# A change to a kernel

A Trainium2 kernel in raw Bass. Each change is traced through the code before it is run; then its result is given, and at the end why.

## The inputs

From the reference program:

~~~python
D_MODEL = 1024
BATCH = 1
SEQ = 256
DEPTH = 2
N_MIXERS = 2
N_ATTN_LAYERS = (DEPTH + 1) // 2
N_HGRN_LAYERS = DEPTH // 2
DILATED_GROUPS = ((128, 1), (512, 4), (2048, 16))
N_GROUPS = len(DILATED_GROUPS)
ATTN_HEADS = 8
ATTN_HEAD_DIM = D_MODEL // ATTN_HEADS
ATTN_WIDTH = ATTN_HEADS * ATTN_HEAD_DIM
NUM_BUCKETS = 32
MAX_DISTANCE = 2048
HGRN_HEADS = 8
HGRN_KDIM = 128
HGRN_VDIM = D_MODEL // HGRN_HEADS
HGRN_FWD = HGRN_HEADS * HGRN_KDIM
HGRN_CHUNK = 64
FFN_HIDDEN = ((8 * D_MODEL // 3 + 255) // 256) * 256
RMS_EPS = 1e-6
kernel_name = "hybrid_dilated_attn_hgrn2_swiglu_adaln"
_drawn_inputs = setup_inputs
def setup_inputs(seed: int = 0) -> dict:
    key = jax.random.key(seed)
    ks = jax.random.split(key, 20)
    f32 = jnp.float32
    def nrm(k, shape, fan_in, mult=1.0):
        return jax.random.normal(k, shape, f32) * (mult * fan_in ** -0.5)
    def gain(k, shape):
        return 1.0 + 0.05 * jax.random.normal(k, shape, f32)
    return {
        "x": jax.random.normal(ks[0], (BATCH, SEQ, D_MODEL), f32),
        "c": jax.random.normal(ks[1], (BATCH, D_MODEL), f32),
        "rel_bias": 0.5 * jax.random.normal(ks[2], (NUM_BUCKETS, N_GROUPS * ATTN_HEADS), f32),
        "ada_w": nrm(ks[3], (DEPTH, D_MODEL, 6 * D_MODEL), D_MODEL, 0.5),
        "ada_b": 0.02 * jax.random.normal(ks[4], (DEPTH, 6 * D_MODEL), f32),
        "norm_mix": gain(ks[5], (DEPTH, D_MODEL)),
        "norm_ffn": gain(ks[6], (DEPTH, D_MODEL)),
        "attn_w_qkv": nrm(ks[7], (N_ATTN_LAYERS, D_MODEL, N_GROUPS * 3 * ATTN_WIDTH), D_MODEL),
        "attn_w_out": nrm(ks[8], (N_ATTN_LAYERS, ATTN_WIDTH, D_MODEL), ATTN_WIDTH),
        "attn_q_gain": gain(ks[9], (N_ATTN_LAYERS, N_GROUPS, ATTN_HEAD_DIM)),
        "attn_k_gain": gain(ks[10], (N_ATTN_LAYERS, N_GROUPS, ATTN_HEAD_DIM)),
        "hgrn_w_in": nrm(ks[11], (N_HGRN_LAYERS, D_MODEL, 2 * HGRN_FWD + 2 * D_MODEL), D_MODEL),
        "hgrn_w_out": nrm(ks[12], (N_HGRN_LAYERS, D_MODEL, D_MODEL), D_MODEL),
        "hgrn_gnorm": gain(ks[13], (N_HGRN_LAYERS, HGRN_VDIM)),
        "hgrn_lower_bounds": jax.random.normal(ks[14], (DEPTH, HGRN_FWD), f32),
        "ffn_w1": nrm(ks[15], (DEPTH, D_MODEL, FFN_HIDDEN), D_MODEL),
        "ffn_w3": nrm(ks[16], (DEPTH, D_MODEL, FFN_HIDDEN), D_MODEL),
        "ffn_w2": nrm(ks[17], (DEPTH, FFN_HIDDEN, D_MODEL), FFN_HIDDEN),
    }
def setup_inputs(seed=0):
    import zlib
    import numpy as np
    out = dict(_drawn_inputs(seed))
    spreads = {}
    factors = {'norm_mix': 4.039,
     'attn_q_gain': 8.0,
     'attn_k_gain': 8.0,
     'hgrn_gnorm': 5.375,
     'hgrn_lower_bounds': 3.429,
     'norm_ffn': 3.932}
    for name, (base, spread) in spreads.items():
        noise = np.random.default_rng([zlib.crc32(name.encode()), seed]).standard_normal(out[name].shape)
        drawn = base * np.exp(spread * noise) if base else spread * noise
        out[name] = __import__('jax').numpy.asarray(drawn.astype(out[name].dtype))
    for name, factor in factors.items():
        out[name] = (out[name] * factor).astype(out[name].dtype)
    return out
~~~

## The kernel

This version passes the check below. Parts that the changes do not touch are left out, as marked.

~~~python
from contextlib import ExitStack
import numpy as np
import concourse.bass as bass
from concourse import mybir
ALU = mybir.AluOpType
ACT = mybir.ActivationFunctionType
AX_X = mybir.AxisListType.X
F32 = mybir.dt.float32
F32R = mybir.dt.float32r
I32 = mybir.dt.int32
P = 128
SEQ = 256
D = 1024
KC = D // P
T = SEQ // P
HEADS = 8
GROUPS = ((128, 1), (512, 4), (2048, 16))
NG = len(GROUPS)
BUCKETS = 32
# ... lines 20 to 29 left out
PAIRS = HEADS // 2
QU = 9
ADA_COLS = D
FIRST = 8
# ... lines 34 to 39 stand in the diff
M_FFN0 = M_OUT0 + 4
M_IN = M_FFN0 + 3 * NF
# ... lines 42 to 57 left out
    rows = np.zeros((NG, NG * HEADS), np.float32)
# ... lines 59 to 62 left out
    masks = [np.eye(P, dtype=np.int32)]
# ... lines 64 to 68 left out
    return np.concatenate(masks, axis=1)
def gh(level):
    return 1 << (level - 1)
def hybrid_trunk(nc, a, out):
    TABLE = 2 * P + P - 1
    GH = NG * HEADS
    with ExitStack() as ctx:
        def sb(name, shape, dt=F32):
            return ctx.enter_context(nc.sbuf_tensor(name, shape, dt))
        def sem(name):
            return ctx.enter_context(nc.semaphore(name))
        bank = [ctx.enter_context(nc.psum_tensor(f"bank{i}", [P, 512], F32)) for i in range(8)]
# ... lines 81 to 83 left out
        ada_w = sb("ada_w", [P, ADA_RING, ADA_COLS])
        acc = sb("acc", [P, 2, ADA_COLS])
        x = sb("x", [P, T, D])
        hT_hi = sb("hT_hi", [P, KC, SEQ], F32R)
        hT_lo = sb("hT_lo", [P, KC, SEQ], F32R)
        oT_hi = sb("oT_hi", [P, KC, SEQ], F32R)
        oT_lo = sb("oT_lo", [P, KC, SEQ], F32R)
        gate = sb("gate", [P, 2, D])
# ... lines 92 to 97 stand in the diff
        mod_b = sb("mod_b", [P, 2, 2, KC])
        lb = sb("lb", [P, 2, KC])
        lbd = sb("lbd", [P, KC])
        small = sb("small", [P, 64])
# ... lines 102 to 104 left out
        def part(at, shape):
            v = arena[:, at:at + int(np.prod(shape))]
            if len(shape) > 1:
                names = "abcd"[:len(shape)]
                v = v.rearrange(f"p ({' '.join(names)}) -> p {' '.join(names)}",
                                **{k: n for k, n in zip(names, shape)})
# ... lines 111 to 117 stand in the diff
        qkn = part(9216, [2, T * 512])
        prob = part(11264, [768])
        probT = part(12032, [768])
        bias = part(12800, [2, NG, SEQ])
        rel3 = qkn[0:NG * BUCKETS + NG, 0, 0:GH]
        tabw = qkn[0:NG * BUCKETS + NG, 0, 64:64 + TABLE]
        tabT = qkn[0:GH, 0, 512:512 + TABLE]
# ... lines 125 to 137 left out
        masks = sb("masks", [P, (LEVELS + 1) * P // 2], I32)
        def hidT(v, n):
            return v[:, 2 * (n % 2):2 * (n % 2) + 2, :]
        scratch = nc.dram_tensor("bias_rows", (GH, TABLE), F32, kind="Internal").ap()
        raw_in = [sem(f"raw_in{i}") for i in range(RAW)]
# ... lines 143 to 155 stand in the diff
            yres_t y_first newton
            r_nat r_tr r_tev r_fg r_k r_ln r_G r_D r_E r_q r_mm r_A r_zero r_X r_o r_oev r_osq r_ored r_oln r_orstd
# ... lines 158 to 160 left out
        def cols_of(w, c0, n, k0, nk):
            return w.rearrange("(k p) n -> p k n", p=P)[:, k0:k0 + nk, c0:c0 + n]
# ... lines 163 to 168 stand in the diff
                    return [(cols_of(w, col(2, 2), 256, 0, 8), 8, 0, 256)]
# ... lines 170 to 172 left out
            if M_IN <= m < M_OUT1:
                c, j = divmod(m - M_IN, 2)
                first = [1024, 0, 2048, 1536, 512, 2560, 3072, 3584][c]
# ... lines 176 to 192 left out
        def hidden_after(r):
            kind, j = ffn_step(r)
# ... lines 195 to 199 left out
        def load_bias(sp, h):
            if h >= 2:
                sp.wait_ge(s["att_nm"], 2 * (h - 1))
            skewed = bass.AP(scratch.tensor, h * TABLE, [[1, P], [HEADS * TABLE, NG], [1, SEQ]])
# ... lines 204 to 209 stand in the diff
                sp.dma_start(rows[r0:r0 + nr, :], src).then_inc(s["rows_in"], 16)
            for g in range(NG):
                sp.wait_ge(s["pool_setup"], 4)
                sp.dma_start(rel3[g * BUCKETS:(g + 1) * BUCKETS, g * HEADS:(g + 1) * HEADS],
                             a["rel_bias"][:, g * HEADS:(g + 1) * HEADS]).then_inc(s["rel_in"], 16)
# ... lines 215 to 234 stand in the diff
            for t in range(T):
                sp.wait_ge(s["res"], 4 * 3 + 2 * (t + 1))
                sp.dma_start(out[0, t * P:(t + 1) * P, :], x[:, t]).then_inc(s["out_done"], 16)
            sp.wait_ge(s["out_done"], 16 * T)
        @block.gpsimd
        def _(pool):
            pool.memset(ident[:], 0.0).then_inc(s["pool_setup"], 1)
# ... lines 242 to 265 stand in the diff
                pool.dma_start(ada_w[:, n % ADA_RING], a["ada_w"][layer, k * P:(k + 1) * P, b * ADA_COLS:(b + 1) * ADA_COLS]
# ... lines 267 to 284 left out
            for half in range(2):
                for level in range(1, LEVELS + 1):
# ... lines 287 to 297 stand in the diff
            return J - 1 if J > LATE else J
        def probs(J):
            return (part(9216, [384]), part(9600, [384])) if second(J) else (prob, probT)
# ... lines 301 to 308 left out
        def _(pe):
# ... lines 310 to 327 left out
            def norm_t(q, t):
# ... lines 329 to 331 left out
                for g in range(2):
                    for k in range(4):
                        c = (4 * g + k) * P
                        mm = nc.tensor.transpose(bank[4 + 2 * t + g][:, k * P:(k + 1) * P], xn[:, t, c:c + P], ident[:])
                    mm.then_inc(s["xn_tr"], 1)
            def first_units(q, m, dst):
                for t in range(T):
                    for j in range(2):
                        if q and (t, j) == (0, 1):
                            norm_t(q, 1)
                        pe.wait_ge(s["xn_lo"], 4 * q + 2 * t + j + 1)
                        unit(m + j, hT_hi, hT_lo, 4, 4 * j, 512, dst, j == 0, j == 1, tiles=(t,))
# ... lines 344 to 352 stand in the diff
                src = acc[:, blk % 2, :]
                if kind == "row":
                    mm = nc.tensor.matmul(bank[b][:], ones[:], src[:, half:half + 512], start=True, stop=True)
                else:
                    for j in range(kind):
# ... lines 358 to 393 stand in the diff
                pr, hh, qt = J // 4, J // 2 % 2, 1 - J % 2
                pe.wait_ge(s["qk_tev"], 6 * (pr + 1))
# ... lines 396 to 400 left out
                for g in range(NG):
                    dst = score_bank(J)[:, g * w:(g + 1) * w] if (g + 1) * w <= 512 else bank[5][:, 0:w]
# ... lines 403 to 414 left out
            def att_values(J):
# ... lines 416 to 427 left out
                mm.then_inc(s["att_pv"], 1)
            def qkv_extra(m):
                pr, j = divmod(m, QU)
                if pr >= 1:
# ... lines 432 to 434 left out
                    if j % 2 == 0 and j > 0:
# ... lines 436 to 447 stand in the diff
            Y = [[bank[0], bank[1]], [bank[2], bank[3]]]
            def out_tile(v, t):
                unit(M_OUT0 + v, oT_hi, oT_lo, 2, 2 * v, 512, Y, v == 0, False, tiles=(t,))
            pe.wait_ge(s["v_ev"], 2 * PAIRS)
            pe.wait_ge(s["qk_norm"], 3 * PAIRS)
# ... lines 453 to 616 left out
        def _(act):
            count = {}
            def copy(dst, src):
                return nc.scalar.activation(dst, src, ACT.Copy)
            def round_unit(m):
                if m >= UNITS:
                    return
                act.wait_ge(raw_in[m % RAW], need[m])
                if m >= SPL:
                    act.wait_ge(s["pe_unit"], m - SPL + 1)
                copy(whi[:, m % SPL, :], raw[:, m % RAW, :]).then_inc(s["rounded"], 1)
            def ada_row(r):
                blk, _, half = TASKS[r]
                layer, what = divmod(blk, ADA_BLOCKS)
                act.wait_ge(s["ada_red"], r + 1)
                dst = late_gate if (layer, what) == (1, 5) else gate[:, what // 5, :]
                copy(dst[:, half:half + 512], bank[7][:]).then_inc(s["ada_ev"], 1)
            def rsqrt(dst, src, ln_sem, out_sem, n, scale):
                nc.scalar.activation(dst, src, ACT.Ln, bias=eps[:, 0:1], scale=scale).then_inc(s[ln_sem], 1)
                act.wait_ge(s[ln_sem], n + 1)
                nc.scalar.activation(dst, dst, ACT.Exp, scale=-0.5).then_inc(s[out_sem], 1)
            def norm_stats(q, t):
                if q:
# ... lines 640 to 646 stand in the diff
                nc.scalar.activation(junk, x[:, t], ACT.Square, accum_out=small[:, t:t + 1]
                                     ).then_inc(s["xn_ssq"], 1)
                act.wait_ge(s["xn_ssq"], 2 * q + t + 1)
                rsqrt(small[:, 2 + t:3 + t], small[:, t:t + 1], "xn_ln", "xn_rstd", 2 * q + t, 1.0 / D)
            def norm_round(q, t):
# ... lines 652 to 687 stand in the diff
            def qk_rsqrt(n):
                act.wait_ge(s["qk_red"], n + 1)
                if n:
                    act.wait_ge(s["qk_norm"], n)
                rsqrt(small[:, 16:24], small[:, 8:16], "qk_ln", "qk_rstd", n, 1.0 / P)
            def qk_evac(n, which):
                pr, g = divmod(n, 3)
                act.wait_ge(s["qk_tr"], 2 * n + which + 1)
# ... lines 696 to 702 stand in the diff
                                     ).then_inc(s["qk_tev"], 1)
            def v_evac(pr, c):
                n = 5 * pr + 3 + c
# ... lines 706 to 712 stand in the diff
                i.then_inc(s["v_ev"], 1)
            def att_exp(J):
# ... lines 715 to 717 left out
                nc.scalar.activation(pr_, pr_, ACT.Exp, bias=stat(J, 2), accum_out=stat(J, 3)).then_inc(s["att_p"], 1)
# ... lines 719 to 728 left out
            def att_out(J):
                h, qt = J // 2, 1 - J % 2
                act.wait_ge(s["att_pv"], J + 1)
# ... lines 732 to 741 stand in the diff
                        att_out(J - 1)
                    if j % 2 == 0 and j < 8:
# ... lines 744 to 757 stand in the diff
            att_exp(LATE)
# ... lines 759 to 816 left out
            def rec_out(half):
# ... lines 818 to 822 left out
                for t in range(T):
                    copy(rV[:, t, half * 512:(half + 1) * 512], bank[6 + t][:]).then_inc(s["r_oev"], 1)
# ... lines 825 to 828 left out
            def rec_out_round(half, t):
                act.wait_ge(s["r_otr"], 2 * half + t + 1)
                nc.scalar.activation(oT_hi[:, 4 * half:4 * half + 4, t * P:(t + 1) * P],
                                     bank[6 + t][:].rearrange("p (h t) -> p h t", t=P), ACT.Copy,
                                     scale=cols[:, GNORM0:GNORM0 + 1]).then_inc(s["r_ohi"], 1)
            def rec_transposed(n):
# ... lines 835 to 840 stand in the diff
                i.then_inc(s["r_tev"], 1)
# ... lines 842 to 899 left out
        def _(dve):
            def fp(v):
                return v.bitcast(F32)
            def split_unit(m):
                if m >= UNITS:
                    return
                dve.wait_ge(s["rounded"], m + 1)
                nc.vector.tensor_tensor(wlo[:, m % SPL, :], raw[:, m % RAW, :], fp(whi[:, m % SPL, :]), ALU.subtract
                                        ).then_inc(s["split"], 1)
            def ada_op(n):
                blk, k = divmod(n, KC)
                if n < 2 * KC:
                    w = first_w[n % FIRST]
                    dve.wait_ge(first_in[n % FIRST], 16 * (n // FIRST + 1))
                else:
                    w = ada_w[:, n % ADA_RING]
# ... lines 916 to 931 stand in the diff
            def ada_evac(r, b=7):
                blk, kind, half = TASKS[r]
# ... lines 934 to 943 stand in the diff
                    dst = late_gate if (layer, what) == (1, 5) else gate[:, what // 5, :]
                    i = nc.vector.tensor_copy(dst[:, half:half + 512], bank[b][:])
# ... lines 946 to 949 left out
                i.then_inc(s["ada_ev"], 1)
            def scale_gain(layer, sub, src, c=0, n=KC):
                first = NORM0 + (2 * sub + layer) * KC + c
                g = cols[:, first:first + n]
                return nc.vector.scalar_tensor_tensor(out=mod_a[:, layer, sub, c:c + n], in0=src, scalar=1.0, in1=g,
                                                      op0=ALU.add, op1=ALU.mult)
            done = [0]
            def refine(y, ss, n, c, inv):
                v, w = small[:, c:c + n], small[:, c + n:c + 2 * n]
                nc.vector.tensor_scalar(v, ss, -0.5 * inv, -0.5 * EPS, ALU.mult, ALU.add)
                nc.vector.tensor_tensor(w, y, y, ALU.mult).then_inc(s["newton"], 1)
                dve.wait_ge(s["newton"], done[0] + 1)
                nc.vector.tensor_tensor(w, w, v, ALU.mult).then_inc(s["newton"], 1)
                dve.wait_ge(s["newton"], done[0] + 2)
                nc.vector.scalar_tensor_tensor(out=y, in0=w, scalar=1.5, in1=y, op0=ALU.add, op1=ALU.mult
                                               ).then_inc(s["newton"], 1)
                dve.wait_ge(s["newton"], done[0] + 3)
                done[0] += 3
            def norm_scale(q, t):
                dve.wait_ge(s["xn_rstd"], 2 * q + t + 1)
                refine(small[:, 2 + t:3 + t], small[:, t:t + 1], 1, 4 + 2 * t, 1.0 / D)
                nc.vector.tensor_scalar(xn[:, t], x[:, t], small[:, 2 + t:3 + t], None, ALU.mult
                                        ).then_inc(s["xn_s"], 1)
            def norm_affine(q, t):
                layer, sub = q // 2, q % 2
                dve.wait_ge(s["xn_tr"], 4 * q + 2 * t + 1)
                for kc in range(4):
                    i = nc.vector.tensor_scalar(hT[:, kc, t * P:(t + 1) * P], bank[4 + 2 * t][:, kc * P:(kc + 1) * P],
                                                mod_a[:, layer, sub, kc:kc + 1], mod_b[:, layer, sub, kc:kc + 1],
                                                ALU.mult, ALU.add)
                i.then_inc(s["xn_aff"], 1)
            def norm_rest(q, t):
                for g in range(2):
                    dve.wait_ge(s["xn_hi"], 4 * q + 2 * t + g + 1)
                    v = lambda y: y[:, 4 * g:4 * g + 4, t * P:(t + 1) * P]
                    nc.vector.tensor_tensor(v(hT_lo), v(hT), fp(v(hT_hi)), ALU.subtract).then_inc(s["xn_lo"], 1)
# ... lines 986 to 997 left out
            def residual(q, last_unit, blocks):
                g = gate[:, 0, :] if q % 2 == 0 else (gate[:, 1, :] if q == 1 else late_gate)
                for b in blocks:
# ... lines 1001 to 1005 left out
                    cut = slice(c * 512, (c + 1) * 512)
                    n = 4 * q + b
                    if n >= 2:
                        dve.wait_ge(s["res"], n - 1)
# ... lines 1010 to 1045 stand in the diff
                    dve.wait_ge(s["qk_rstd"], n)
                nc.vector.tensor_reduce(small[:, 8:16], sq[:, :, :].rearrange("p t (h d) -> p (t h) d", d=P), AX_X,
                                        ALU.add).then_inc(s["qk_red"], 1)
            def qk_normalise(n):
                dve.wait_ge(s["qk_rstd"], n + 1)
                if n >= 2:
                    dve.wait_ge(s["qk_tr"], 2 * (n - 1))
# ... lines 1053 to 1059 stand in the diff
                                                bank[b + t][:].rearrange("p (h d) -> p h d", d=P), r, ALU.mult)
                i.then_inc(s["qk_norm"], 1)
# ... lines 1062 to 1093 left out
            def att_out(J):
                h, qt = J // 2, 1 - J % 2
                dve.wait_ge(s["ot_hi"], J + 1)
                cut = slice(qt * P, (qt + 1) * P)
                nc.vector.tensor_tensor(oT_lo[:, h, cut], out_bank(J)[:, ::-1], fp(oT_hi[:, h, cut]), ALU.subtract
                                        ).then_inc(s["ot_ev"], 1)
            def qkv_extra(m):
                pr, j = divmod(m, QU)
                J = 4 * (pr - 1) + j // 2
                if pr >= 1 and j % 2 == 0 and j > 0:
# ... lines 1104 to 1118 stand in the diff
                    ada_evac(r)
            split_unit(M_OUT0 + AHEAD)
# ... lines 1121 to 1138 left out
            def ffn(f, base):
                q = 2 * f + 1
                boundary(q, base - 1)
                for r in range(3 * NF):
# ... lines 1143 to 1155 left out
                    if jt is not None:
                        n = NF * f + jt
                        dve.wait_ge(s["f_hi"], n + 1)
                        nc.vector.tensor_tensor(hidT(oT_lo, n), bank[6][:].rearrange("p (k t) -> p k t", k=2),
                                                fp(hidT(oT_hi, n)), ALU.subtract).then_inc(s["f_lo"], 1)
# ... lines 1161 to 1168 left out
            nc.vector.memset(Am, 0.0).then_inc(s["r_zero"], 1)
# ... lines 1170 to 1175 stand in the diff
                    cut = slice(h * SEQ, (h + 1) * SEQ)
                    i = nc.vector.tensor_scalar(forget[:, cut], rk[half][:, cut], lb[:, 1, c:c + 1],
# ... lines 1178 to 1180 left out
                nc.vector.tensor_scalar(rk[half], forget, -1.0, 1.0, ALU.mult, ALU.add).then_inc(s["r_k"], 1)
# ... lines 1182 to 1279 left out
                rec_out_rest(1, t)
# ... lines 1281 to 1302 stand in the diff
    return [(half, 2 * (step - first) + i) for i in range(2)] if first <= step < first + 5 else []
# ... lines 1304 to 1324 left out
~~~

## The check

Each version is built for the chip and then run in the instruction-level simulator with its race detector on. The run must end, and the outputs must be finite and agree with the reference within bounds. A version can fail by a data race, a semaphore race, a deadlock, NaN or inf, wrong values, a read of memory that it has not written, or a refusal by the build. The simulator fills memory that was never written with NaN and refuses most reads of bytes that still belong to an earlier tile.

## Change 1, to the kernel above

~~~diff
--- before.py
+++ after.py
@@ -34,6 +34,7 @@
 ADA_RING = 2
 ADA_BLOCKS = 6 * D // ADA_COLS
 ADA_LATE = 2 * KC + PAIRS * QU + 4
+ORDER0 = (0, 2, 4, 1, 3, 5, 6, 7, 8)
 LEVELS = 8
 PRODUCTS = LEVELS + 2
 M_OUT0 = PAIRS * QU
@@ -92,6 +93,7 @@
         ident = sb("ident", [P, P])
         ones = sb("ones", [P, P])
         rows = sb("rows", [64, P])
+        crow = sb("crow", [KC, P])
         cols = sb("cols", [P, 64])
         cact = sb("cact", [P, KC])
         mod_a = sb("mod_a", [P, 2, 2, KC])
@@ -111,7 +113,7 @@
             return v
         hT = part(0, [KC, SEQ])
         xn = part(3072, [T, D])
-        first_w = [part(at, [ADA_COLS]) for at in (0, 1024, 2048, 5120, 6144, 7168, 8192, 11264)]
+        first_w = [part(at, [ADA_COLS]) for at in (2048, 5120, 6144, 7168, 8192, 11264, 12288, 13312)]
         qT = part(0, [2, NG, 2 * SEQ])
         kT = part(3072, [2, NG, 2 * SEQ])
         vN = part(6144, [2, T, NG * 2 * P])
@@ -143,13 +145,13 @@
         ada_in = [sem(f"ada_in{i}") for i in range(ADA_RING)]
         first_in = [sem(f"first_in{i}") for i in range(FIRST)]
         bias_in = [sem(f"bias_in{i}") for i in range(2)]
-        names = """x_in rows_in masks_in rel_in tab_out out_done
+        names = """x_in c_in rows_in masks_in rel_in tab_out out_done
             rounded split pe_unit
             pool_setup
-            cols_t cols_s cact_s lbd_s lb_s
-            ada_used ada_half ada_red ada_ev adab_in0 adab_in1 ada_zero
+            c_t cols_t cols_s cact_s lbd_s lb_s
+            ada_used ada_red ada_ev adab_in0 adab_in1 ada_zero
             tab_mm tab_cp
-            xn_ssq xn_ln xn_rstd xn_s xn_tr xn_aff xn_aff_s xn_hi xn_lo res
+            h0_raw h0_aff h0_aff_s xn_ssq xn_ln xn_rstd xn_s xn_tr xn_aff xn_aff_s xn_hi xn_lo res
             qk_sq qk_red qk_ln qk_rstd qk_norm qk_tr qk_tev v_ev
             att_s att_m att_nm att_p att_rs att_pn att_tr pt_ev att_pv ot_hi ot_ev
             f_sil f_hid f_tr f_hi f_lo
@@ -163,6 +165,7 @@
         def pieces(m):
             if m < M_OUT0:
                 pr, j = divmod(m, QU)
+                j = ORDER0[j] if pr == 0 else j
                 w = a["attn_w_qkv"][0]
                 col = lambda g, which: (3 * g + which) * D + pr * 256
                 if j == 8:
@@ -204,6 +207,7 @@
             sp.dma_start(bias[:, h % 2], skewed).then_inc(bias_in[h % 2], 16)
         @block.sync
         def _(sp):
+            sp.dma_start(crow[:], a["c"].rearrange("a (k d) -> (a k) d", d=P)).then_inc(s["c_in"], 16)
             sp.dma_start(x[:], a["x"][0].rearrange("(t p) d -> p t d", p=P)).then_inc(s["x_in"], 16)
             for n, (name, r0, nr) in enumerate(ROWS):
                 src = a[name].rearrange(ROW_AP[name], d=P)
@@ -215,20 +219,23 @@
             sp.dma_start(rel3[NG * BUCKETS:, :], a["mask_rows"]).then_inc(s["rel_in"], 16)
             sp.dma_start(tabw, a["distance_table"]).then_inc(s["rel_in"], 16)
             for m in range(UNITS):
-                if m == 0:
-                    sp.wait_ge(s["ada_used"], KC)
+                if m < 2:
+                    sp.wait_ge(s["ada_used"], (5, KC)[m])
                 if m >= RAW:
                     sp.wait_ge(s["split"], m - RAW + 1)
                 for src, nk, c0, n in pieces(m):
                     slot = raw[:, m % RAW, :].rearrange("p (k n) -> p k n", k=nk)
                     sp.dma_start(slot[:, :, c0:c0 + n], src).then_inc(raw_in[m % RAW], 16)
                 if m == 2:
-                    sp.dma_start(masks[:], a["pair_masks"]).then_inc(s["masks_in"], 16)
                     sp.wait_ge(s["tab_cp"], 1)
                     sp.dma_start(scratch, tabT).then_inc(s["tab_out"], 16)
+                if m == 6:
                     sp.wait_ge(s["tab_out"], 16)
+                    sp.wait_ge(s["ada_used"], 2 * KC)
                     load_bias(sp, 0)
                     load_bias(sp, 1)
+                if m == 20:
+                    sp.dma_start(masks[:], a["pair_masks"]).then_inc(s["masks_in"], 16)
                 for h in range(2, HEADS):
                     if m == QU * (h // 2 + 1) + 4 * (h % 2):
                         load_bias(sp, h)
@@ -242,24 +249,33 @@
             pool.memset(ones[:], 1.0).then_inc(s["pool_setup"], 1)
             pool.memset(eps[:], EPS).then_inc(s["pool_setup"], 1)
             pool.memset(rel3, 0.0).then_inc(s["pool_setup"], 1)
-            pool.wait_ge(s["pool_setup"], 1)
-            pool.affine_select(out=ident[:], in_=ident[:], compare_op=ALU.not_equal, fill=1.0, base=0,
-                               pattern=[[-1, P]], channel_multiplier=1).then_inc(s["pool_setup"], 1)
+            def ada_bias(layer, b):
+                blk = ADA_BLOCKS * layer + b
+                pool.wait_ge(s["ada_zero"], blk + 1)
+                src, dst = a["ada_b"][layer:layer + 1, b * ADA_COLS:(b + 1) * ADA_COLS], acc[0:1, blk % 2, :]
+                if blk < 2:
+                    src = halves(a["ada_b"][0:1, :], blk)
+                    dst = dst.rearrange("p (w c) -> p w c", w=2)
+                pool.dma_start(dst, src).then_inc(s[f"adab_in{blk % 2}"], 16)
             for n in range(2 * ADA_BLOCKS * KC):
                 layer, b, k = n // (ADA_BLOCKS * KC), n // KC % ADA_BLOCKS, n % KC
-                if k == 0:
-                    blk = ADA_BLOCKS * layer + b
-                    if blk >= 2:
-                        pool.wait_ge(s["ada_red"], tasks_until(blk - 2))
-                        pool.memset(acc[:, blk % 2], 0.0).then_inc(s["ada_zero"], 1)
-                    pool.wait_ge(s["ada_zero"], max(1, blk))
-                    pool.dma_start(acc[0:1, blk % 2, :], a["ada_b"][layer:layer + 1, b * ADA_COLS:(b + 1) * ADA_COLS]
-                                   ).then_inc(s[f"adab_in{blk % 2}"], 16)
+                blk = ADA_BLOCKS * layer + b
+                if k == 0 and blk >= 2:
+                    pool.wait_ge(s["ada_red"], tasks_until(blk - 2))
+                    pool.memset(acc[:, blk % 2], 0.0).then_inc(s["ada_zero"], 1)
+                if k == 0 and blk:
+                    ada_bias(layer, b)
                 if n < 2 * KC:
                     if n >= FIRST:
-                        pool.wait_ge(s["ada_used"], n - FIRST + 1)
-                    pool.dma_start(first_w[n % FIRST], a["ada_w"][layer, k * P:(k + 1) * P, b * ADA_COLS:(b + 1) * ADA_COLS]
-                                   ).then_inc(first_in[n % FIRST], 16)
+                        pool.wait_ge(s["ada_used"], KC if n == FIRST else n - FIRST + 1)
+                    pool.dma_start(first_w[n % FIRST].rearrange("p (w c) -> p w c", w=2),
+                                   halves(a["ada_w"][0, k * P:(k + 1) * P, :], blk)).then_inc(first_in[n % FIRST], 16)
+                    if n == 1:
+                        pool.wait_ge(s["pool_setup"], 1)
+                        pool.affine_select(out=ident[:], in_=ident[:], compare_op=ALU.not_equal, fill=1.0, base=0,
+                                           pattern=[[-1, P]], channel_multiplier=1).then_inc(s["pool_setup"], 1)
+                    if n == 2:
+                        ada_bias(0, 0)
                     continue
                 if n >= 2 * KC + ADA_RING:
                     pool.wait_ge(s["ada_used"], n - ADA_RING + 1)
@@ -287,11 +303,28 @@
                     rec_diff(half, level)
         PURE = PAIRS * QU
         def chunk_end(n):
+            if n < 3:
+                return 4 + n
             pr, c = divmod(n, 5)
             return pr * QU + (2 * c + 2 if c < 4 else 9)
+        def chunk_bank(n):
+            return 4 if n == 2 else 2 * (n % 2)
         def blocks_of(qt):
             return [(g, kt) for g in range(NG) for kt in range(qt + 1)]
         LATE = 4 * (PAIRS - 1)
+        def qk_bank(n, which):
+            return bank[7] if n < 3 and which else bank[6]
+        def qk_sets(m):
+            pr, j = divmod(m, QU)
+            if pr == 0:
+                return [(j - 5, which) for which in range(2)] if 5 <= j <= 7 else []
+            return [(3 * pr + (j - 3) // 2, (j - 3) % 2)] if pr < PAIRS and 3 <= j <= 8 else []
+        def qk_last(m):
+            pr, j = divmod(m, QU)
+            first = 3 if pr == 0 else 1
+            step = 1 if pr == 0 else 2
+            n, odd = divmod(j - first, step)
+            return 3 * pr + n if pr < PAIRS and odd == 0 and 0 <= n < 3 else None
         def second(J):
             return J > LATE and J % 2 == 1
         def before(J):
@@ -344,9 +377,9 @@
             pv = [0, 0]
             def reduce_task(r, b=7):
                 blk, kind, half = TASKS[r]
-                pe.wait_ge(s["ada_half" if r == 1 else "ada_used"], KC * (blk + 1))
-                if r:
-                    pe.wait_ge(s["ada_ev"], 1 if r == 2 else r)
+                pe.wait_ge(s["ada_used"], KC * (blk + 1))
+                if r > 1:
+                    pe.wait_ge(s["ada_ev"], r)
                 if pv[0]:
                     pe.wait_ge(s["ot_ev"], pv[0])
                 pv[1] = r + 1
@@ -358,36 +391,60 @@
                         mm = nc.tensor.matmul(bank[b][:, j:j + 1], src[:, half + j * P:half + (j + 1) * P],
                                               ones[:, 0:1], start=True, stop=True)
                 mm.then_inc(s["ada_red"], 1)
+            pe.wait_ge(s["c_in"], 16)
+            pe.wait_ge(s["pool_setup"], 5)
+            nc.tensor.transpose(bank[0][:, 0:KC], crow[:], ident[0:KC, 0:KC]).then_inc(s["c_t"], 1)
             pe.wait_ge(s["rows_in"], 16 * len(ROWS))
-            pe.wait_ge(s["pool_setup"], 5)
-            nc.tensor.transpose(bank[0][:, 0:NROWS], rows[0:NROWS, :], ident[0:NROWS, 0:NROWS]).then_inc(s["cols_t"], 1)
+            nc.tensor.transpose(bank[1][:, 0:NROWS], rows[0:NROWS, :], ident[0:NROWS, 0:NROWS]).then_inc(s["cols_t"], 1)
             pe.wait_ge(s["rel_in"], 16 * 5)
-            nc.tensor.matmul(bank[1][0:GH, 0:TABLE], rel3, tabw, start=True, stop=True).then_inc(s["tab_mm"], 1)
+            nc.tensor.matmul(bank[2][0:GH, 0:TABLE], rel3, tabw, start=True, stop=True).then_inc(s["tab_mm"], 1)
             for t in range(T):
                 norm_t(0, t)
-            for r in range(3):
-                reduce_task(r, 3 if r < 2 else 2)
+            reduce_task(0, 3)
+            def half_unit(m, half, tiles):
+                n = m % 3
+                b = chunk_bank(n)
+                for t in tiles:
+                    pe.wait_ge(s["xn_lo"], 2 * half + t + 1)
+                    unit(m, hT_hi, hT_lo, 4, 4 * half, 512, [[bank[b]], [bank[b + 1]]], half == 0, half == 1, tiles=(t,))
+            pe.wait_ge(s["cact_s"], 1)
+            pe.wait_ge(s["cols_s"], 1)
+            half_unit(0, 0, (0, 1))
             pe.wait_ge(s["tab_cp"], 1)
+            half_unit(1, 0, (0, 1))
+            pe.wait_ge(s["h0_raw"], 2)
+            pe.wait_ge(s["h0_aff_s"], 2)
+            half_unit(2, 0, (0,))
+            reduce_task(1)
+            half_unit(2, 0, (1,))
             def qkv_unit(m):
+                if m < 6:
+                    half_unit(m, 1, (0, 1))
+                    return
                 pr, j = divmod(m, QU)
                 n = 5 * pr + min(j // 2, 4)
-                if j % 2 == 0 and n >= 2:
+                if j % 2 == 0:
                     c = (n - 2) % 5
                     if c < 3:
                         pe.wait_ge(s["qk_norm"], 3 * ((n - 2) // 5) + c + 1)
                     else:
                         pe.wait_ge(s["v_ev"], 2 * ((n - 2) // 5) + c - 2)
-                b = 2 * (n % 2)
+                b = chunk_bank(n)
                 nk, w = (8, 256) if j == 8 else (4, 512)
                 unit(m, hT_hi, hT_lo, nk, 0 if j == 8 else 4 * (j % 2), w, [[bank[b]], [bank[b + 1]]],
                      j % 2 == 0, j % 2 == 1 or j == 8)
             def qk_transposes(n, which):
                 pe.wait_ge(s["qk_norm"], n + 1)
-                pe.wait_ge(s["qk_tev"], 2 * n + which)
+                if n >= 3:
+                    pe.wait_ge(s["qk_tev"], 2 * n + which)
+                elif n:
+                    pe.wait_ge(s["qk_tev"], 2 * n + which - 1)
+                elif which:
+                    pe.wait_ge(s["ada_ev"], 2)
                 for h in range(2):
                     for t in range(T):
                         c = t * 512 + (2 * which + h) * P
-                        mm = nc.tensor.transpose(bank[6][:, h * SEQ + t * P:h * SEQ + (t + 1) * P],
+                        mm = nc.tensor.transpose(qk_bank(n, which)[:, h * SEQ + t * P:h * SEQ + (t + 1) * P],
                                                  qkn[:, n % 2, c:c + P], ident[:])
                 mm.then_inc(s["qk_tr"], 1)
             def att_scores(J):
@@ -436,12 +493,10 @@
                         att_values(J - 1)
                     if j % 2 == 1:
                         att_transposes(J)
-                if pr < PAIRS and 3 <= j <= 8:
-                    qk_transposes(3 * pr + (j - 3) // 2, (j - 3) % 2)
-            first_units(0, 0, [[bank[0]], [bank[1]]])
-            for m in range(PURE):
-                if m >= 2:
-                    qkv_unit(m)
+                for n, which in qk_sets(m):
+                    qk_transposes(n, which)
+            for m in range(3, PURE):
+                qkv_unit(m)
                 qkv_extra(m)
                 for r in tasks_at(m):
                     reduce_task(r)
@@ -640,7 +695,7 @@
                     act.wait_ge(s["res"], 4 * (q - 1) + 2 * (t + 1))
                 else:
                     act.wait_ge(s["x_in"], 16)
-                    act.wait_ge(s["pool_setup"], 3)
+                    act.wait_ge(s["pool_setup"], 4)
                 if q or t:
                     act.wait_ge(s["xn_ssq"], 2 * q + t)
                 junk = part(2048, [D]) if q else sq[:, :, :].rearrange("p a b -> p (a b)")
@@ -652,36 +707,56 @@
                 layer, sub = q // 2, q % 2
                 cut = slice(t * P, (t + 1) * P)
                 act.wait_ge(s["xn_tr"], 4 * q + 2 * t + 2)
-                if q == 0:
-                    act.wait_ge(s["xn_aff"], t + 1)
-                    copy(hT_hi[:, 0:4, cut], hT[:, 0:4, cut]).then_inc(s["xn_hi"], 1)
-                    act.wait_ge(s["ada_ev"], 3)
                 for kc in range(4, KC):
                     i = nc.scalar.activation(hT[:, kc, cut], bank[5 + 2 * t][:, (kc - 4) * P:(kc - 3) * P],
                                              ACT.Identity, bias=mod_b[:, layer, sub, kc:kc + 1],
                                              scale=mod_a[:, layer, sub, kc:kc + 1])
                 i.then_inc(s["xn_aff_s"], 1)
-                if q:
-                    act.wait_ge(s["xn_aff"], 2 * q + t + 1)
-                    copy(hT_hi[:, 0:4, cut], hT[:, 0:4, cut]).then_inc(s["xn_hi"], 1)
-                act.wait_ge(s["xn_aff_s"], 2 * q + t + 1)
+                act.wait_ge(s["xn_aff"], 2 * q + t - 1)
+                copy(hT_hi[:, 0:4, cut], hT[:, 0:4, cut]).then_inc(s["xn_hi"], 1)
+                act.wait_ge(s["xn_aff_s"], 2 * q + t - 1)
                 copy(hT_hi[:, 4:8, cut], hT[:, 4:8, cut]).then_inc(s["xn_hi"], 1)
-            act.wait_ge(s["cols_s"], 1)
-            nc.scalar.activation(cact[:], cols[:, 0:KC], ACT.Silu).then_inc(s["cact_s"], 1)
-            act.wait_ge(s["lbd_s"], 1)
-            nc.scalar.activation(lb[:, 0, :], lbd[:], ACT.Sigmoid).then_inc(s["lb_s"], 1)
+            act.wait_ge(s["c_t"], 1)
+            nc.scalar.activation(cact[:], bank[0][:, 0:KC], ACT.Silu).then_inc(s["cact_s"], 1)
             nc.scalar.preload_act_table_set("natural_log_exp_and_others")
             for t in range(T):
                 norm_stats(0, t)
+            act.wait_ge(s["tab_mm"], 1)
+            copy(tabT, bank[2][0:GH, 0:TABLE]).then_inc(s["tab_cp"], 1)
+            act.wait_ge(s["newton"], 3)
+            for t in range(T):
+                nc.scalar.activation(xn[:, t], x[:, t], ACT.Copy, scale=small[:, 2 + t:3 + t]).then_inc(s["xn_s"], 1)
+            for t in range(T):
+                act.wait_ge(s["xn_tr"], 2 * t + 2)
+                copy(hT[:, 4:8, t * P:(t + 1) * P], bank[5 + 2 * t][:].rearrange("p (k t) -> p k t", k=4)
+                     ).then_inc(s["h0_raw"], 1)
+            def first_round(half, t):
+                cut = slice(t * P, (t + 1) * P)
+                first = 4 * half + (2 if t == 0 or half else 0)
+                for kc in range(first, 4 * half + 4):
+                    src = hT[:, kc, cut] if half else bank[4 + 2 * t][:, kc * P:(kc + 1) * P]
+                    i = nc.scalar.activation(hT[:, kc, cut], src, ACT.Identity, bias=mod_b[:, 0, 0, kc:kc + 1],
+                                             scale=mod_a[:, 0, 0, kc:kc + 1])
+                i.then_inc(s["h0_aff_s"], 1)
+                act.wait_ge(s["h0_aff_s"], 2 * half + t + 1)
+                if half or t == 0:
+                    act.wait_ge(s["h0_aff"], (0, 1, 2)[half + t] + 1 if half else 1)
+                copy(hT_hi[:, 4 * half:4 * half + 4, cut], hT[:, 4 * half:4 * half + 4, cut]).then_inc(s["xn_hi"], 1)
             round_unit(0)
-            norm_round(0, 0)
+            act.wait_ge(s["ada_ev"], 1)
+            first_round(0, 0)
+            first_round(0, 1)
             round_unit(1)
-            norm_round(0, 1)
+            round_unit(2)
+            act.wait_ge(s["h0_raw"], 2)
+            act.wait_ge(s["ada_ev"], 2)
+            first_round(1, 0)
+            first_round(1, 1)
             def qk_square(n):
                 act.wait_ge(s["pe_unit"], chunk_end(5 * (n // 3) + n % 3))
                 if n:
                     act.wait_ge(s["qk_red"], n)
-                b = 2 * ((5 * (n // 3) + n % 3) % 2)
+                b = chunk_bank(5 * (n // 3) + n % 3)
                 for t in range(T):
                     i = nc.scalar.activation(sq[:, t], bank[b + t][:], ACT.Square)
                 i.then_inc(s["qk_sq"], 1)
@@ -696,7 +771,7 @@
                 if pr >= 2:
                     act.wait_ge(s["att_s"], 4 * (pr - 1))
                 view = lambda y: y.rearrange("p (b t) -> p b t", t=P)
-                dst, src = view((qT, kT)[which][:, pr % 2, g, :]), view(bank[6][:])
+                dst, src = view((qT, kT)[which][:, pr % 2, g, :]), view(qk_bank(n, which)[:])
                 if which == 0:
                     src = src[:, :, ::-1]
                 nc.scalar.activation(dst, src, ACT.Copy, scale=gains[:, which * NG + g:which * NG + g + 1]
@@ -706,7 +781,7 @@
                 act.wait_ge(s["pe_unit"], chunk_end(n))
                 if pr >= 2:
                     act.wait_ge(s["att_pv"], 4 * (pr - 1))
-                b = 2 * (n % 2)
+                b = chunk_bank(n)
                 for t in range(T):
                     i = copy(vN[:, pr % 2, t, 512:768], bank[b + t][:, 0:256]) if c else \
                         copy(vN[:, pr % 2, t, 0:512], bank[b + t][:])
@@ -732,10 +807,10 @@
                 copy(oT_hi[:, h, qt * P:(qt + 1) * P], out_bank(J)[:, ::-1]).then_inc(s["ot_hi"], 1)
             def qkv_extra(m):
                 pr, j = divmod(m, QU)
-                if pr < PAIRS and j in (1, 3, 5):
-                    qk_square(3 * pr + j // 2)
-                if pr < PAIRS and j in (2, 4, 6):
-                    qk_rsqrt(3 * pr + j // 2 - 1)
+                if qk_last(m - 1) is not None:
+                    qk_rsqrt(qk_last(m - 1))
+                if qk_last(m) is not None:
+                    qk_square(qk_last(m))
                 if pr >= 1:
                     J = 4 * (pr - 1) + j // 2
                     if j % 2 == 0 and j > 0:
@@ -744,14 +819,13 @@
                         att_exp(J)
                     if j % 2 == 1:
                         att_evac(J)
-                if pr < PAIRS:
-                    if 3 <= j <= 8:
-                        qk_evac(3 * pr + (j - 3) // 2, (j - 3) % 2)
-                    if j >= 7:
-                        v_evac(pr, j - 7)
+                for n, which in qk_sets(m):
+                    qk_evac(n, which)
+                if pr < PAIRS and j >= 7:
+                    v_evac(pr, j - 7)
             gains = cols[:, GAIN0:GAIN0 + 2 * NG]
             act.wait_ge(s["cols_s"], 2)
-            for m in range(PURE):
+            for m in range(1, PURE):
                 round_unit(m + AHEAD)
                 qkv_extra(m)
             round_unit(M_OUT0 + AHEAD)
@@ -835,6 +909,9 @@
                 half = n // 2
                 act.wait_ge(s["r_tr"], n + 1)
                 dst = rq[half] if n % 2 else rk[half]
+                if n == 0:
+                    act.wait_ge(s["lbd_s"], 1)
+                    nc.scalar.activation(lb[:, 0, :], lbd[:], ACT.Sigmoid).then_inc(s["lb_s"], 1)
                 for g in range(2):
                     i = nc.scalar.activation(dst[:, g * 512:(g + 1) * 512], bank[6 + g][:],
                                              ACT.Silu if n % 2 else ACT.Sigmoid)
@@ -916,16 +993,8 @@
                     dve.wait_ge(ada_in[n % ADA_RING], 16 * ((n - 2 * KC) // ADA_RING + 1))
                 if k == 0:
                     dve.wait_ge(s[f"adab_in{blk % 2}"], 16 * (blk // 2 + 1))
-                if n < 2 * KC:
-                    for half, signal in enumerate(("ada_half", "ada_used")):
-                        if n:
-                            dve.wait_ge(s[signal], n)
-                        cut = slice(half * 512, (half + 1) * 512)
-                        nc.vector.scalar_tensor_tensor(out=acc[:, blk % 2, cut], in0=w[:, cut],
-                                                       scalar=cact[:, k:k + 1], in1=acc[:, blk % 2, cut],
-                                                       op0=ALU.mult, op1=ALU.add).then_inc(s[signal], 1)
-                    return
-                dve.wait_ge(s["ada_used"], n)
+                if n:
+                    dve.wait_ge(s["ada_used"], n)
                 nc.vector.scalar_tensor_tensor(out=acc[:, blk % 2], in0=w, scalar=cact[:, k:k + 1],
                                                in1=acc[:, blk % 2], op0=ALU.mult, op1=ALU.add
                                                ).then_inc(s["ada_used"], 1)
@@ -934,10 +1003,9 @@
                 layer = blk // ADA_BLOCKS
                 dve.wait_ge(s["ada_red"], r + 1)
                 src = bank[b][:, 0:KC]
-                if blk == 1:
-                    c = half // P
-                    i = scale_gain(layer, 0, bank[b][:, 0:kind], c, kind)
-                    i.then_inc(s["ada_ev"], 1)
+                if blk < 2:
+                    nc.vector.tensor_copy(mod_b[:, 0, 0, 4 * blk:4 * blk + 4], bank[b][:, 0:4])
+                    scale_gain(0, 0, bank[b][:, 4:8], 4 * blk, 4).then_inc(s["ada_ev"], 1)
                     return
                 what = blk % ADA_BLOCKS
                 if what in (2, 5):
@@ -1010,36 +1078,54 @@
                     nc.vector.tensor_tensor(sq[:, b % 2], bank[b][:], g[:, cut], ALU.mult).then_inc(s["yres_t"], 1)
                     dve.wait_ge(s["yres_t"], n + 1)
                     nc.vector.tensor_tensor(x[:, t, cut], x[:, t, cut], sq[:, b % 2], ALU.add).then_inc(s["res"], 1)
-            nc.vector.memset(acc[:], 0.0).then_inc(s["ada_zero"], 1)
-            dve.wait_ge(s["cols_t"], 1)
-            nc.vector.tensor_copy(cols[:, 0:NROWS], bank[0][:, 0:NROWS]).then_inc(s["cols_s"], 1)
-            dve.wait_ge(s["cols_s"], 1)
-            nc.vector.tensor_scalar(cols[:, GAIN0:GAIN0 + NG], cols[:, GAIN0:GAIN0 + NG], float(P) ** -0.5, None,
-                                    ALU.mult).then_inc(s["cols_s"], 1)
-            nc.vector.tensor_tensor(lbd[:], cols[:, LB0 + KC:LB0 + 2 * KC], cols[:, LB0:LB0 + KC], ALU.subtract
-                                    ).then_inc(s["lbd_s"], 1)
-            dve.wait_ge(s["lb_s"], 1)
-            nc.vector.tensor_scalar(lb[:, 1, :], lb[:, 0, :], -1.0, 1.0, ALU.mult, ALU.add).then_inc(s["lbd_s"], 1)
+            def first_affine(half, t):
+                cut = slice(t * P, (t + 1) * P)
+                for kc in range(4 * half, 4 * half + 2):
+                    src = hT[:, kc, cut] if half else bank[4 + 2 * t][:, kc * P:(kc + 1) * P]
+                    i = nc.vector.tensor_scalar(hT[:, kc, cut], src, mod_a[:, 0, 0, kc:kc + 1],
+                                                mod_b[:, 0, 0, kc:kc + 1], ALU.mult, ALU.add)
+                i.then_inc(s["h0_aff"], 1)
+            def first_rest(half, t):
+                dve.wait_ge(s["xn_hi"], 2 * half + t + 1)
+                v = lambda y: y[:, 4 * half:4 * half + 4, t * P:(t + 1) * P]
+                nc.vector.tensor_tensor(v(hT_lo), v(hT), fp(v(hT_hi)), ALU.subtract).then_inc(s["xn_lo"], 1)
+            for blk in range(2):
+                nc.vector.memset(acc[:, blk], 0.0).then_inc(s["ada_zero"], 1)
             dve.wait_ge(s["cact_s"], 1)
-            dve.wait_ge(s["ada_zero"], 1)
-            for n in range(2 * KC):
+            for n in range(KC):
                 ada_op(n)
                 if n == 1:
-                    dve.wait_ge(s["tab_mm"], 1)
-                    nc.vector.tensor_copy(tabT, bank[1][0:GH, 0:TABLE]).then_inc(s["tab_cp"], 1)
-                if n in (4, 5):
-                    norm_scale(0, n - 4)
-                if n == 12:
-                    ada_evac(0, 3)
+                    dve.wait_ge(s["cols_t"], 1)
+                    nc.vector.tensor_copy(cols[:, NORM0:NORM0 + NROWS], bank[1][:, 0:NROWS]).then_inc(s["cols_s"], 1)
+                    dve.wait_ge(s["cols_s"], 1)
+                    nc.vector.tensor_scalar(cols[:, GAIN0:GAIN0 + NG], cols[:, GAIN0:GAIN0 + NG], float(P) ** -0.5,
+                                            None, ALU.mult).then_inc(s["cols_s"], 1)
+                    nc.vector.tensor_tensor(lbd[:], cols[:, LB0 + KC:LB0 + 2 * KC], cols[:, LB0:LB0 + KC],
+                                            ALU.subtract).then_inc(s["lbd_s"], 1)
+                if n == 3:
+                    dve.wait_ge(s["xn_rstd"], 2)
+                    refine(small[:, 2:4], small[:, 0:2], 2, 4, 1.0 / D)
             split_unit(0)
-            ada_evac(1, 3)
+            ada_evac(0, 3)
+            dve.wait_ge(s["ada_ev"], 1)
+            dve.wait_ge(s["xn_tr"], 1)
+            first_affine(0, 0)
+            first_rest(0, 0)
+            first_rest(0, 1)
+            ada_op(KC)
+            split_unit(1)
+            for n in range(KC + 1, KC + 4):
+                ada_op(n)
+            split_unit(2)
+            for n in range(KC + 4, 2 * KC):
+                ada_op(n)
+            ada_evac(1)
             dve.wait_ge(s["ada_ev"], 2)
-            norm_affine(0, 0)
-            ada_evac(2, 2)
-            norm_rest(0, 0)
-            norm_affine(0, 1)
-            split_unit(1)
-            norm_rest(0, 1)
+            dve.wait_ge(s["h0_raw"], 2)
+            first_affine(1, 0)
+            first_affine(1, 1)
+            first_rest(1, 0)
+            first_rest(1, 1)
             def qk_reduce(n):
                 dve.wait_ge(s["qk_sq"], n + 1)
                 if n:
@@ -1053,7 +1139,7 @@
                 if n == 0:
                     dve.wait_ge(s["tab_out"], 16)
                 refine(small[:, 16:24], small[:, 8:16], 8, 32, 1.0 / P)
-                b = 2 * ((5 * (n // 3) + n % 3) % 2)
+                b = chunk_bank(5 * (n // 3) + n % 3)
                 for t in range(T):
                     r = small[:, 16 + 4 * t:20 + 4 * t].rearrange("p (h o) -> p h o", o=1).to_broadcast([P, 4, P])
                     i = nc.vector.tensor_tensor(qkn[:, n % 2, t * 512:(t + 1) * 512].rearrange("p (h d) -> p h d", d=P),
@@ -1104,15 +1190,15 @@
                     att_out(J - 1)
                 if pr >= 1 and j % 2 == 0 and j < 8:
                     att_max(J)
-                ada_op(2 * KC + m)
+                for n in range(ada_done(m - 1), ada_done(m)):
+                    ada_op(2 * KC + n)
                 if pr >= 1 and j % 2 == 0 and j < 8:
                     att_normalise(J)
-                if pr < PAIRS:
-                    if j in (1, 3, 5):
-                        qk_reduce(3 * pr + j // 2)
-                    if j in (2, 4, 6):
-                        qk_normalise(3 * pr + j // 2 - 1)
-            for m in range(PURE):
+                if qk_last(m - 1) is not None:
+                    qk_normalise(qk_last(m - 1))
+                if qk_last(m) is not None:
+                    qk_reduce(qk_last(m))
+            for m in range(1, PURE):
                 split_unit(m + AHEAD)
                 qkv_extra(m)
                 for r in tasks_at(m):
@@ -1170,6 +1256,10 @@
             dve.wait_ge(s["r_zero"], 1)
             def rec_gates(half):
                 dve.wait_ge(s["r_tev"], 2 * half + 1)
+                if half == 0:
+                    dve.wait_ge(s["lb_s"], 1)
+                    nc.vector.tensor_scalar(lb[:, 1, :], lb[:, 0, :], -1.0, 1.0, ALU.mult, ALU.add
+                                            ).then_inc(s["lbd_s"], 1)
                 dve.wait_ge(s["lbd_s"], 2)
                 for h in range(4):
                     c = 4 * half + h
@@ -1281,22 +1371,25 @@
             split_unit(M_OUT1 + 2 + AHEAD)
             ffn(1, M_FFN1)
             residual(3, UNITS - 1, range(4))
-ROWS = [("c", 0, 8), ("norm_mix", 8, 16), ("norm_ffn", 24, 16), ("attn_q_gain", 40, 3), ("attn_k_gain", 43, 3),
-        ("hgrn_lower_bounds", 46, 16), ("hgrn_gnorm", 62, 1)]
-ROW_AP = {"c": "a (k d) -> (a k) d", "norm_mix": "a (k d) -> (a k) d", "norm_ffn": "a (k d) -> (a k) d",
+ROWS = [("norm_mix", 0, 16), ("norm_ffn", 16, 16), ("attn_q_gain", 32, 3), ("attn_k_gain", 35, 3),
+        ("hgrn_lower_bounds", 38, 16), ("hgrn_gnorm", 54, 1)]
+ROW_AP = {"norm_mix": "a (k d) -> (a k) d", "norm_ffn": "a (k d) -> (a k) d",
           "attn_q_gain": "a g d -> (a g) d", "attn_k_gain": "a g d -> (a g) d",
           "hgrn_lower_bounds": "a (k d) -> (a k) d", "hgrn_gnorm": "a d -> a d"}
-NROWS = 63
+NROWS = 55
 NORM0, GAIN0, LB0, GNORM0 = 8, 40, 46, 62
+def halves(v, blk):
+    return v.rearrange("p (w h c) -> p w h c", w=ADA_BLOCKS, h=2)[:, 0:2, blk, :]
 TASKS = [(blk, kind, c0) for blk in range(2 * ADA_BLOCKS)
-         for kind, c0 in ([("row", 0), ("row", 512)] if blk % ADA_BLOCKS in (2, 5) else
-                          [(KC // 2, 0), (KC // 2, 512)] if blk == 1 else [(KC, 0)])]
+         for kind, c0 in ([("row", 0), ("row", 512)] if blk % ADA_BLOCKS in (2, 5) else [(KC, 0)])]
 def tasks_until(block):
     return sum(1 for t in TASKS if t[0] <= block)
 def tasks_at(m):
-    late = {3: [9], 8: [10], 14: [11], 15: [12], 20: [13]}
-    return {9: [3], 10: [4], 18: [5], 26: [6]}.get(m, []) + late.get(m - M_FFN0, [])
-AT_NORM = {1: (7, 8), 2: (14, 15)}
+    late = {3: [8], 8: [9], 14: [10], 15: [11], 20: [12]}
+    return {9: [2], 10: [3], 18: [4], 26: [5]}.get(m, []) + late.get(m - M_FFN0, [])
+def ada_done(m):
+    return -(-max(0, m - 2) * PAIRS * QU // (PAIRS * QU - 3))
+AT_NORM = {1: (6, 7), 2: (13, 14)}
 TRANSPOSED = (2, 4, 8, 10)
 def products_at(step):
     half, first = (0, 5) if step < 11 else (1, 11)
~~~

### Trace

1. The hunks, in order.
 - Constants and buffers: `ORDER0`, and `crow` [8,128].
 - `first_w` moves to 2048, 5120..8192, 11264, 12288, 13312.
 - Semaphores: `ada_half` goes; `c_in c_t h0_raw h0_aff h0_aff_s` come.
 - `pieces`: reorders the units of pair 0.
 - SP: loads `crow`; new waits at m=0, 1, 6; masks move to m=20.
 - Pool: `ada_bias`, half-block loads, `affine_select` after n=1.
 - Helpers: `chunk_end`, `chunk_bank`, `qk_bank`, `qk_sets`, `qk_last`.
 - PE: `c` in bank 0, rows in bank 1, table in bank 2; `half_unit` on banks 0-5.
 - ACT: `first_round`, raw copies, `norm_round` counts, Sigmoid moved to `rec_transposed`.
 - DVE: one op per ada step, `first_affine`, `first_rest`, new start order, `ada_done`.
 - Tables: ROWS, NROWS=55, TASKS, `tasks_at`, AT_NORM.

2. Rows and columns. The row counts 16+16+3+3+16+1 give 55. Copied to `cols[:, 8:63]`, they put the norms at 8, gains at 40, bounds at 46 and gnorm at 62, which match the unchanged constants. The c columns now come from `bank[0][:, 0:KC]` straight into `cact`. Closed.

3. Arena overlap. `hT` is 0..2047 and `xn` 3072..5119; the new `first_w` slots touch neither, so raw copies into `hT` may run beside the loads. `qkn` is 9216..11263 and holds the table, also clear. Slots 6 and 7 (12288..14335) cover `bias` at 12800. `load_bias(sp, 0)` comes after `sp.wait_ge(s["ada_used"], 2 * KC)`. `vN` pair 0 covers slots at 6144 and 7168, but `v_evac` waits for units that need `xn_lo` 4, which follows `ada_evac(1)` and all 16 ada steps. Closed.

4. Half blocks. `halves` picks 512 columns of shift and 512 of scale. Eight reduced columns hold shift 0:4 and scale 4:8, and `ada_evac` writes `mod_b` and `mod_a` at `4*blk`. The bias source and destination are both [1,2,512]. Does the bias land before `ada_op(0)`? `ada_zero` 1 precedes the DMA and `adab_in0` 16 precedes the op. For block 1 the pool waits `ada_zero` 2; for block 2 its own memset makes it 3. Slot 0 is refilled at n=8 after `ada_used` 8. Closed.

5. Start-up cycle? PE needs `c_in` and `pool_setup` 5. Pool reaches `affine_select` after two DMAs without a blocking wait. ACT makes `cact`; DVE passes n=1 (`cols_t`), then n=3 (`xn_rstd` 2, from x and eps), giving `newton` 3. SP issues unit 0 at `ada_used` 5. ACT copies the table after `tab_mm`, scales xn, takes raw halves, rounds unit 0; DVE then splits it. `reduce_task(0, 3)` waits 8 and DVE evacuates. No wait points back. Later, DVE's `split_unit(1)` waits for ACT's `round_unit(1)`, placed after `first_round(0, 1)`, which needs only `ada_ev` 1 and its own counts. PE's task 1 needs `ada_used` 16, whose splits 2 and 3 need only rounded units. SPL and RAW are in omitted lines; a ring of two would need `pe_unit` 1 for rounding unit 2, and PE finishes unit 0 without it. Closed.

6. First-norm counts. `h0_aff` goes (0,0)=1, (1,0)=2, (1,1)=3; ACT waits 1, 2, 3 in those cases. `(0,1)` has `first`=0, so ACT writes all four chunks and needs no DVE count. `xn_hi` and `xn_lo` still total 4. `xn_aff` and `xn_aff_s` lose two each, hence `2 * q + t - 1`, the old value minus 2. In-place reads of `hT` 4..7 follow `h0_raw` 2 on both engines. Closed for the printed lines; other waits on these names may be in omitted lines.

7. PSUM reuse. Chunk 0 uses banks 0/1, after `cact_s` and `cols_s` 1. Chunk 1 uses 2/3, after `tab_cp`, and bank 3's task 0 was evacuated before `xn_lo` 1. Chunk 2 uses 4/5: bank 4's readers finish before `xn_lo` 1 and bank 5's before `h0_raw` 2. Task 1 writes bank 7, read by the second raw copy, also `h0_raw` 2. Each bank's group opens in half 0 and continues in units 3-5 with no other PE write to the bank between them, so no `first_mm` clears a partial sum. Closed.

8. Two readers of bank 4. ACT's `first_round(0, 0)` reads columns 256:512 while DVE's `first_affine(0, 0)` reads 0:256. Both are released by `ada_ev` 1 and nothing orders them; the `h0_aff` wait comes after ACT's reads. The Trainium skill's PSUM page states that ScalarE and VectorE reads of one bank and quadrant collide in hardware, disjoint columns included. There is no write here, so it is not a conventional data race. Whether the simulator models a read/read collision is not shown. This stays open as a chip hazard and a risk for the check.

9. Pair 0 pipeline. Units 3, 4, 5 complete chunks 0, 1, 2; `chunk_end` gives 4, 5, 6. `qk_last` is 0, 1, 2 at m=3, 4, 5. At m=4 ACT does `qk_rsqrt(0)` then `qk_square(1)`; DVE does `qk_normalise(0)` then `qk_reduce(1)`, so statistics are read before replacement. Transposes at m=5 need `qk_norm` 1. At m=6 chunk 3 takes banks 2/3 after `qk_norm` 2; at m=8 chunk 4 takes 0/1 after `qk_norm` 3; at m=9 chunk 5 takes 2/3 after `v_ev` 1. For pair 1 `qk_last` returns at j=1, 3, 5, the old schedule.

10. Banks 6 and 7 for transposes. For (0,1) PE waits `ada_ev` 2. For n=1 the waits are `qk_tev` 1 and 2, for n=2 they are 3 and 4: precisely the previous user of each bank. Could task 2 at m=9 overwrite bank 7 under `qk_evac(2, 1)`? PE's unit 9 waits `v_ev` 1, whose `v_evac` follows that evacuation on ACT's strict FIFO and reads its unit later. The skill warns that same-engine reads after writes need a wait, but this is completion of earlier reads before a later completion on the strict FIFO. It closes. `qkn` 0 is overwritten only after `tab_out` 16, and slot reuse at n=2 waits `qk_tr` 2.

11. Ada schedule. `ada_done(2)`=0, `ada_done(3)`=2, `ada_done(9)`=8, `ada_done(18)`=18, `ada_done(26)`=27, `ada_done(35)`=36. Tasks 2/3 need 8 steps at m=9 and m=10, task 4 needs 16 at 18, task 5 needs 24 at 26. Block 4 reuses `acc[0]` after `ada_red` 4, met at m=10, before DVE needs step 16 at m=17. TASKS shrinks from 17 to 16 and printed indices fall by one. The user of the last task is in omitted lines.

12. Lower bounds. ACT waits `lbd_s` 1 before Sigmoid; DVE waits `lb_s` 1, makes `lbd_s` 2, then waits 2. No cycle, since `r_tev` 1 comes from ACT after `lb_s`.

13. Weighing. The printed counts, banks and slots agree. The riskiest new storage access is chunk 2 in banks 4/5, closed by `pe.wait_ge(s["h0_raw"], 2)` with the `xn_lo` wait. The remaining risk is the unordered ACT/DVE reading of bank 4, which would show as a bank conflict if the detector counts reads. A pass is the more likely forecast.

Verdict before the run: it passes the check (chance of passing: 70 in 100).

### Result

The version failed with a data race.

~~~text
PsumBankConflict: PSUM bank conflict (core 0): DVE READ(bank4) and the earlier Activation READ(bank4) both use PSUM bank 4, partitions 0-31, and nothing orders them: the earlier instruction is Activation instruction #15 and engine DVE is only synchronized with Activation instructions through #13.
Prior Instruction I-5188 : ACT Activation out=[dt.float32@arena_set+768:[[14336, 128], [1, 128]]] in=[dt.float32@bank4_set+384:[[512, 128], [1, 128]], dt.float32@mod_b_set+3:[[32, 128], [1, 1]], dt.float32@mod_a_set+3:[[32, 128], [1, 1]], 0] func=ActivationFunctionType.Identity  update:S[h0_aff_s]++1
Current Instruction I-6322 : DVE TensorScalarPtr wait:S[xn_tr]>=1 out=[dt.float32@arena_set:[[14336, 128], [1, 128]]] in=[dt.float32@bank4_set:[[512, 128], [1, 128]], dt.float32@mod_a_set:[[32, 128], [1, 1]], dt.float32@mod_b_set:[[32, 128], [1, 1]]] op0=AluOpType.mult reverse0=False op1=AluOpType.add reverse1=False apply_transpose=False is_tensor_scalar_addr=False is_scalar_tensor_tensor=False is_tensor_tensor_scan=False negate_second_output=False 
~~~

## Trying a fix

Step 8 of the trace found this fault. I-5188 is ACT's kc=3 read of bank 4 in `first_round(0, 0)`; I-6322 is DVE's kc=0 read in `first_affine(0, 0)`, whose `xn_tr` wait does not order it after ACT's reads of bank 4 there. A repair can order the readers; `h0_aff_s` 1 already marks ACT's end.

~~~diff
--- before.py
+++ after.py
@@ -1110,4 +1110,5 @@
             dve.wait_ge(s["ada_ev"], 1)
             dve.wait_ge(s["xn_tr"], 1)
+            dve.wait_ge(s["h0_aff_s"], 1)
             first_affine(0, 0)
             first_rest(0, 0)
~~~

ACT finishes both reads of bank 4 before DVE starts its two. No cycle arises: ACT increments `h0_aff_s` before it waits for `h0_aff` 1. The next `h0_aff_s` increment follows that wait, so it comes after DVE's wait and cannot race with it. Half 1 reads `hT`, and banks 5 to 7 have one reader each there. The remaining risk is a count in a left-out line or a later fault that this one hid. Chance of passing: 77 in 100.

The patched version passed the check.

The run confirms that ordering the two reads of bank 4 satisfies the check; the patched version was not run on a chip. The patch cures the fault and keeps the split of the work. It gives up the overlap between ACT's two reads and DVE's two. "banks 5 to 7 have one reader each there" holds for the first norm's transposes; later DVE's `ada_evac(1)` reads bank 7 too, ordered through `h0_raw` 2 and `ada_red` 2.

## Why change 1 failed

The deciding rule is in the message and on the Trainium skill's PSUM page: two engines may not use one bank and quadrant unordered, reads and disjoint columns included.

Before the change the readers had separate banks: `norm_affine` on DVE read `bank[4 + 2 * t]`, and `norm_round` on ACT read `bank[5 + 2 * t]`.

On a chip the reads could return wrong values: on overlap, the page reports `PSUM_COLLISION` and mostly wrong data for readers. Both sides start at one signal, so overlap is likely; not run.

The trace in hindsight. Step 8 found the exact pair, then left it open: "There is no write here, so it is not a conventional data race." It treated the check's handling of two reads as unknown, although the page that it cited counts them as a collision. The printed `src = hT[:, kc, cut] if half else bank[4 + 2 * t][:, kc * P:(kc + 1) * P]` on both engines, with no wait between them, was enough to forecast a failure.

Step 7 closed the bank question by asking only who overwrites a bank, so it never paired its readers. Step 13 then weighed this unordered pair as a remaining risk and forecast a pass. The recounted values of steps 6 and 11 hold. The patched version passed, so the check met no second fault behind this one.

To carry over. When a change lets two engines access one PSUM bank in the same 32-partition quadrant, even if both only read, look for waits that order one access after the other, directly or through another engine; a shared starting semaphore and disjoint columns do not keep them apart.
